# A change to a kernel

A Trainium2 kernel in raw Bass. Each change is traced through the code before it is run; then its result is given, and at the end why.

## The inputs

From the reference program:

~~~python
D_MODEL = 1024
BATCH = 1
SEQ = 512
DEPTH = 2
DEC_BATCH = 1
DEC_SEQ = 256
PAST_LEN = 128
N_MIXERS = 2
N_A = (DEPTH + 1) // 2
N_B = DEPTH // 2
CHUNK = 64
EPS = 1e-6
MLSTM_HEADS = 4
MLSTM_QK = D_MODEL // 2
MLSTM_V = D_MODEL
MLSTM_DK = MLSTM_QK // MLSTM_HEADS
MLSTM_DV = MLSTM_V // MLSTM_HEADS
MLSTM_IN = 2 * MLSTM_QK + 2 * MLSTM_V + 4 * MLSTM_HEADS
M_INIT = -1e30
GLA_HEADS = 4
GLA_K = D_MODEL // 2
GLA_V = D_MODEL
GLA_DK = GLA_K // GLA_HEADS
GLA_DV = GLA_V // GLA_HEADS
GLA_RANK = 16
GLA_TAU = 16.0
GLA_IN = 2 * GLA_K + 2 * GLA_V + 2 * GLA_RANK
D_FF = ((8 * D_MODEL // 3 + 255) // 256) * 256
kernel_name = "bidir_mlstm_gla_hybrid_encoder"
_drawn_inputs = setup_inputs
def setup_inputs(seed: int = 0) -> dict:
    key = jax.random.key(seed)
    ks = jax.random.split(key, 20)
    f32 = jnp.float32
    nrm = lambda k, s, sc: jax.random.normal(k, s, f32) * sc
    gate_offset = jnp.repeat(jnp.array([0.0, 3.0, 0.0, 3.0], f32), MLSTM_HEADS)
    return {
        "x_prompt": nrm(ks[0], (BATCH, SEQ, D_MODEL), 1.0),
        "x_sample": nrm(ks[1], (DEC_BATCH, DEC_SEQ, D_MODEL), 1.0),
        "norm_mix_g": 1.0 + nrm(ks[2], (DEPTH, D_MODEL), 0.02),
        "norm_ffn_g": 1.0 + nrm(ks[3], (DEPTH, D_MODEL), 0.02),
        "norm_final_g": 1.0 + nrm(ks[4], (D_MODEL,), 0.02),
        "mlstm_w_in": nrm(ks[5], (N_A, D_MODEL, MLSTM_IN), D_MODEL ** -0.5),
        "mlstm_b_gate": gate_offset + nrm(ks[6], (N_A, 4 * MLSTM_HEADS), 0.1),
        "mlstm_head_g": 1.0 + nrm(ks[7], (N_A, MLSTM_V), 0.02),
        "mlstm_w_out": nrm(ks[8], (N_A, MLSTM_V, D_MODEL), MLSTM_V ** -0.5),
        "gla_w_in": nrm(ks[9], (N_B, D_MODEL, GLA_IN), D_MODEL ** -0.5),
        "gla_w_a2": nrm(ks[10], (N_B, 2, GLA_RANK, GLA_K), GLA_RANK ** -0.5),
        "gla_b_a": nrm(ks[11], (N_B, 2, GLA_K), 0.1),
        "gla_head_g": 1.0 + nrm(ks[12], (N_B, GLA_V), 0.02),
        "gla_w_out": nrm(ks[13], (N_B, GLA_V, D_MODEL), GLA_V ** -0.5),
        "ffn_w_gu": nrm(ks[14], (DEPTH, D_MODEL, 2 * D_FF), D_MODEL ** -0.5),
        "ffn_w_down": nrm(ks[15], (DEPTH, D_FF, D_MODEL), D_FF ** -0.5),
    }
def setup_inputs(seed=0):
    import zlib
    import numpy as np
    out = dict(_drawn_inputs(seed))
    spreads = {}
    factors = {'norm_ffn_g': 2.774,
     'norm_final_g': 2.872,
     'mlstm_head_g': 3.997,
     'gla_b_a': 2.954,
     'gla_head_g': 6.312}
    for name, (base, spread) in spreads.items():
        noise = np.random.default_rng([zlib.crc32(name.encode()), seed]).standard_normal(out[name].shape)
        drawn = base * np.exp(spread * noise) if base else spread * noise
        out[name] = __import__('jax').numpy.asarray(drawn.astype(out[name].dtype))
    for name, factor in factors.items():
        out[name] = (out[name] * factor).astype(out[name].dtype)
    return out
~~~

## The kernel

This version passes the check below. Parts that the changes do not touch are left out, as marked.

~~~python
from contextlib import ExitStack
import concourse.bass as bass
from concourse import mybir
F32 = mybir.dt.float32
F32R = mybir.dt.float32r
ALU = mybir.AluOpType
ACT = mybir.ActivationFunctionType
P = 128
SEQS = (512, 256)
T = sum(SEQS)
HT = T // 2
TT = T // P
D = 1024
KC = D // P
NH = 4
DK = 128
DV = 256
QK = NH * DK
DFF = 2816
W = 256
EPS = 1e-6
M_INIT = -1e30
GLA_TAU = 16.0
RANK = 16
PIVOT = P // 2 - 1
BLOCKS = (8, 8, 6)
PAIRS = 25
# ... lines 28 to 34 stand in the diff
LAST_T = (3, 3, 3, 3, 5, 5)
OUTS = [(0, 0), (0, 1), (0, 2), (0, 3), (1, 3), (1, 2), (1, 1), (1, 0), (0, 4), (0, 5), (1, 5), (1, 4)]
TURN_AT, SCORES_AT = (4, 6), 7
OUT_BANKS = [6 + i % 2 for i in range(12 * NH)]
GATE_BANK = 4
MAXIMA_AT = (1, 4, 8)
MAXIMA_BANKS = [(7, 6, 5)] + [(5, 5, 5)] * (NH - 1)
# ... lines 42 to 46 left out
KEY_BANK = (7, 3)
# ... lines 48 to 61 left out
def build(nc, x_prompt, x_sample, norm_mix_g, norm_ffn_g, norm_final_g,
# ... lines 63 to 65 left out
    w_in = [w[0].rearrange("(k p) n -> p k n", p=P) for w in (mlstm_w_in, gla_w_in)]
# ... lines 67 to 69 left out
    with ExitStack() as ctx:
        def sb(name, shape, dt=F32, to=ctx):
            return to.enter_context(nc.sbuf_tensor(name, shape, dt))
        def sem(name):
            return ctx.enter_context(nc.semaphore(name))
# ... lines 75 to 80 left out
        xT = sb("xT", [P, KC, T])
# ... lines 82 to 91 left out
        raw, w_hi, w_lo = zip(slot_0, slot_1)
        decay, hs_m = (decay_0, decay_1), (hs_m0, hs_m1)
        x_keep = nc.dram_tensor("x_keep", [P, KC, T], F32).ap()
        ht = sb("ht", [P, 4, HT])
# ... lines 96 to 100 left out
        rstd = sb("rstd", [P, 2, HT])
        sq_sum = sb("sq_sum", [P, 2, HT])
# ... lines 103 to 107 left out
        ones = sb("ones", [P, P])
        ident = sb("ident", [P, P])
        with ExitStack() as r:
            vec_rows = sb("vec_rows", [64, P], F32, r)
            cols = sb("cols", [P, TT, 100], F32, r)
            gate_raw = sb("gate_raw", [P, KC, 2 * RANK], F32, r)
        w_a2 = sb("w_a2", [96, 2, QK], F32R)
        vec = sb("vec", [P, 64])
        gate_bias = sb("gate_bias", [P, 1])
# ... lines 117 to 119 left out
        eps_col = sb("eps_col", [P, 1])
        x_sq = sb("x_sq", [P, TT])
        rms = sb("rms", [P, 2, TT])
# ... lines 123 to 125 left out
        h_hi = sb("h_hi", [P, KC, T], F32R)
        h_lo = sb("h_lo", [P, KC, T], F32R)
        state = sb("state", [P, 2, DV])
        hs_g = [sb("hs_g0", [P, TT, DV]), hs_g1]
# ... lines 130 to 132 left out
        HV = 2 * T + TT * (DV + 1)
        HR = -(-HV // 4) * 4
        with ExitStack() as r:
            xs = sb("xs", [P, TT, D], F32, r)
# ... lines 137 to 142 left out
        with ExitStack() as r:
            g_hi = sb("g_hi", [P, KC, P], F32R, r)
            g_lo = sb("g_lo", [P, KC, P], F32R, r)
            with ExitStack() as r2:
                g_pre = sb("g_pre", [100, T], F32, r2)
                g_soft = sb("g_soft", [100, T], F32, r2)
                g_log = sb("g_log", [64, T], F32, r2)
                g_cum = sb("g_cum", [64, T], F32, r2)
                g_cols = sb("g_cols", [P, T], F32, r2)
            with ExitStack() as r2:
                sg = sb("sg", [P, 4, HT], F32, r2)
                at = sb("at", [P, 4, HT], F32, r2)
                w_a2_raw = sb("w_a2_raw", [96, 2, QK], F32, r2)
        o_gate = sb("o_gate", [P, KC, T])
        bank = [ctx.enter_context(nc.psum_tensor(f"bank{i}", [P, 512], F32)) for i in range(8)]
        q_of = [qkv[:, h, 0:T] for h in range(NH)]
        k_of = [qkv[:, h, T:2 * T] for h in range(NH)]
        v_all = qkv[:, :, 2 * T:HV].rearrange("p h (t n) -> p h t n", t=TT)
        y_hi = [y_parts[:, c // 2, (c % 2) * T:(c % 2 + 1) * T] for c in range(KC)]
        y_lo = [y_parts[:, c // 2, (2 + c % 2) * T:(3 + c % 2) * T] for c in range(KC)]
# ... lines 163 to 169 stand in the diff
        y_stored = sem("y_stored")
        x_kept = sem("x_kept")
        x_back = [sem(f"x_back{i}") for i in range(4)]
        consts = sem("consts")
        vec_t, vec_ready = sem("vec_t"), sem("vec_ready")
# ... lines 175 to 181 stand in the diff
        ht_ready, hi_ready, lo_ready = sem("ht_ready"), sem("hi_ready"), sem("lo_ready")
        gw_zero, gw_hi, gw_lo = sem("gw_zero"), sem("gw_hi"), sem("gw_lo")
        gate_mm, gate_rows = sem("gate_mm"), sem("gate_rows")
        gate_act, gate_dve = sem("gate_act"), sem("gate_dve")
        cols_t, cols_ready = sem("cols_t"), sem("cols_ready")
        v_ones = sem("v_ones")
        a_hi_done, a_ready = sem("a_hi_done"), sem("a_ready")
        st_ready, cm_ready, exp_done, mask_done, p_ready = (
            sem("st_ready"), sem("cm_ready"), sem("exp_done"), sem("mask_done"), sem("p_ready"))
        pv_ready, den_step, fin_done = sem("pv_ready"), sem("den_step"), sem("fin_done")
# ... lines 192 to 197 left out
        a_mm, a_taken, a_masked, a_summed = sem("a_mm"), sem("a_taken"), sem("a_masked"), sem("a_summed")
        a2_zero, a2_split, rows_hi = sem("a2_zero"), sem("a2_split"), sem("rows_hi")
        kt_ready, kt_taken, u_ready, first_state, state_step = (
            sem("kt_ready"), sem("kt_taken"), sem("u_ready"), sem("first_state"), sem("state_step"))
        o_mm = sem("o_mm")
        gate_done = sem("gate_done")
        fin_scaled, last_sq, tok_sum, rms_done, rms_inv, fin_t = (
            sem("fin_scaled"), sem("last_sq"), sem("tok_sum"), sem("rms_done"), sem("rms_inv"), sem("fin_t"))
        fin_copied = [sem(f"fin_copied{i}") for i in range(2)]
        halves = [slice(0, HT), slice(HT, T)]
# ... lines 208 to 233 stand in the diff
                sp.dma_start(gate_bias[at_p:at_p + 4, :],
                             mlstm_b_gate[0, c:c + 4].rearrange("(p a) -> p a", a=1)).then_inc(bias_loaded, 16)
            def keep_x(L):
                sp.wait_ge(ht_ready, NORM_S[2 * L] + 16)
                sp.dma_start(x_keep[:, :, :], xT[:, :, :]).then_inc(x_kept, 16)
            def bring_x(n):
                sp.dma_start(xT[:, 2 * n:2 * n + 2, :], x_keep[:, 2 * n:2 * n + 2, :]).then_inc(x_back[n], 16)
            def load_gate(L, h):
                n = 2 * (PAIRS * L + PO) + h
                sp.wait_ge(w_lo_ready, n if h else n - 1)
# ... lines 244 to 302 left out
        def _(pe):
            def mm(out, lhsT, rhs, start, stop):
                return nc.tensor.matmul(out, lhsT, rhs, start=start, stop=stop)
            def side_by_side(groups, parts, half, kdim, before=None, k_from=0, k_end=True):
                r_hi, r_lo = parts
                lasts = []
                for k in range(k_from, kdim):
                    if before is not None:
                        before(k)
                    r0, r1 = r_hi(k)[:, halves[half]], r_lo(k)[:, halves[half]]
                    end = k == kdim - 1 and k_end
                    for out, wh, wl in groups:
                        mm(out, wh(k), r0, k == 0, False)
                        mm(out, wh(k), r1, False, False)
                        last = mm(out, wl(k), r0, False, end)
                        if end:
                            lasts.append(last)
                return lasts
            h_of = (lambda k: h_hi[:, k, :]), (lambda k: h_lo[:, k, :])
            y_of = (lambda k: y_hi[k]), (lambda k: y_lo[k])
            a_of = (lambda k: a_hi[:, k, :]), (lambda k: a_lo[:, k, :])
            def tile_begin(q, s):
                pe.wait_ge(w_lo_ready, 2 * q + s + 1)
                pe.wait_ge(taken[s], 4 * q)
            def of_tile(s, g):
                cs = slice(g % 2 * P, (g % 2 + 1) * P)
                return bank[4 * s + g][:, 0:HT], lambda k: w_hi[s][:, k, cs], lambda k: w_lo[s][:, k, cs]
            def tile_group(s, g, parts, kdim, before=None):
                last, = side_by_side([of_tile(s, g)], parts, g // 2, kdim, before)
                last.then_inc(mm_done[s], 1)
            def tile_seq(q, s, parts, kdim, before=(None,) * 4, hook=None):
                hook = hook or {}
                tile_begin(q, s)
                for g in range(4):
                    tile_group(s, g, parts, kdim, before[g])
# ... lines 338 to 347 stand in the diff
                    pe.wait_ge(lo_ready, NORM_S[e] + 8 * half + k + 1)
                return before
# ... lines 350 to 374 stand in the diff
                return before
            def first_out(L, g, k0, k1):
                for last in side_by_side([of_tile(0, g)], y_of, g // 2, k1, y_before(L, g // 2), k0, k1 == KC):
                    last.then_inc(mm_done[0], 1)
            def gate_filler(q0):
                at = [0]
                def fill(n):
                    for _ in range(n):
                        unit, step = divmod(at[0], 3 * KC)
                        h, g = divmod(unit, 4)
                        k, part = divmod(step, 3)
                        if step == 0:
# ... lines 387 to 390 left out
                            else:
                                before = unit - 1
                                pe.wait_ge(taken[before // 4 % 2], 4 * (q0 + PO + before // 8) + before % 4 + 1)
                        cs = slice(g % 2 * P, (g % 2 + 1) * P)
# ... lines 395 to 486 left out
            def gla(q0):
# ... lines 488 to 604 left out
                pe.wait_ge(taken[1], 4 * (q0 + POUT))
                pe.wait_ge(a_taken, 3 * NH)
                return lambda g: turn(NH - 1, g, 4 + g)
# ... lines 608 to 643 stand in the diff
                    pe.wait_ge(a2_split, 2)
                    pe.wait_ge(taken[0], 4 * (q0 + PK) + 4)
                    logit(0, 0, 0, 3)
                    pe.wait_ge(taken[1], 4 * (q0 + PK) + 4)
                    logit(0, 0, 1, 7)
                for i in range(2):
                    for s in range(2):
                        tile_begin(i + q0 + PVAL, s)
                        for t in range(TT):
                            out = bank[4 * s + t // 2][:, (t % 2) * W:(t % 2 + 1) * W]
                            ts = slice(t * P, (t + 1) * P)
                            for k in range(KC):
                                mm(out, h_hi[:, k, ts], w_hi[s][:, k, :], k == 0, False)
                                mm(out, h_lo[:, k, ts], w_hi[s][:, k, :], False, False)
                                last = mm(out, h_hi[:, k, ts], w_lo[s][:, k, :], False, k == KC - 1)
# ... lines 659 to 718 left out
                        def before(k):
                            pe.wait_ge(a_ready, f0 + 4 * (k // 2) + 2 * half + k % 2 + 1)
# ... lines 721 to 736 left out
            for half in range(2):
# ... lines 738 to 747 left out
                for t in range(3 * half, 3 * half + 3):
                    for hf in range(2):
# ... lines 750 to 755 left out
                        for c in range(4):
                            last = nc.tensor.transpose(bank[1 + n % 4][:, c * P:(c + 1) * P],
# ... lines 758 to 760 left out
        def _(act):
            def split(q, s, wait=True):
                act.wait_ge(raw_loaded[s], 16 * (q + 1))
                if wait:
                    act.wait_ge(mm_done[s], 4 * q)
                nc.scalar.copy(w_hi[s][:, :, :], raw[s][:, :, :]).then_inc(w_hi_ready, 1)
            def split_gate(L, h):
                n = PAIRS * L + PO
                act.wait_ge(raw_loaded[h % 2], 16 * (n + h // 2 + 1))
                act.wait_ge(mm_done[(h + 1) % 2 if h else 0], 4 * (n + (h + 1) // 2))
                nc.scalar.copy(w_hi[0][:, :, :], raw[0][:, :, :]).then_inc(w_hi_ready, 1)
            def take_gate(L, u):
                h, g = divmod(u, 4)
# ... lines 774 to 780 stand in the diff
            def high(s, out):
                act.wait_ge(ht_ready, s + 1)
                nc.scalar.copy(out, ht[:, s % 4, :]).then_inc(hi_ready, 1)
            def log_exp_table():
                nc.scalar.preload_act_table_set("natural_log_exp_and_others")
            def norm_rstd(e, half):
                act.wait_ge(ss_done, 2 * e + half + 1)
                nc.scalar.activation(rstd[:, half, :], bank[3 * half][:, 0:HT], ACT.Ln,
                                     bias=eps_col[:, 0:1], scale=1.0 / D).then_inc(ln_done, 1)
                act.wait_ge(ln_done, 2 * e + half + 1)
                nc.scalar.activation(rstd[:, half, :], rstd[:, half, :], ACT.Exp, scale=-0.5).then_inc(rstd_done, 1)
            def norm_high(e, half, chunks=range(KC)):
# ... lines 793 to 798 stand in the diff
                norm_rstd(e, 1)
                norm_high(e, 1)
            def y_high(L, h, g):
                high(Y_S[L] + 4 * h + g, y_hi[2 * h + g % 2][:, halves[g // 2]])
            def take(q, s, g, b=None):
                act.wait_ge(mm_done[s], 4 * q + (g + 1))
                return bank[4 * s + g if b is None else b][:, 0:HT]
            def head_norm(h, hs, order, taken):
                for n, t in enumerate(order):
# ... lines 808 to 810 left out
                    nc.scalar.activation(junk[:, :], hs[:, t, :], ACT.Square,
                                         accum_out=head_sq[:, h % 2, t:t + 1]).then_inc(hsq_done, 1)
                act.wait_ge(hsq_done, TT * (h + 1))
                nc.scalar.activation(head_rstd[:, h % 2, :], head_sq[:, h % 2, :], ACT.Ln,
                                     bias=eps_col[:, 0:1], scale=1.0 / DV).then_inc(hln_done, 1)
                act.wait_ge(hln_done, h + 1)
                nc.scalar.activation(head_rstd[:, h % 2, :], head_rstd[:, h % 2, :], ACT.Exp,
                                     scale=-0.5).then_inc(hrstd_done, 1)
# ... lines 819 to 821 left out
            def mlstm():
# ... lines 823 to 842 left out
                for h in range(NH):
# ... lines 844 to 855 left out
                    else:
                        act.wait_ge(mm_done[1], 4 * POUT)
# ... lines 858 to 869 stand in the diff
                    order = (3, 2, 1, 0, 5, 4)
                    head_norm(h, hs_m[h % 2], order,
# ... lines 872 to 875 left out
            def softplus(h, d, out):
                n = 2 * h + d
                act.wait_ge(z_abs, n + 1)
                nc.scalar.activation(out, out, ACT.Exp).then_inc(z_exp, 1)
# ... lines 880 to 897 left out
            def gla():
# ... lines 899 to 936 left out
                for h in range(NH):
# ... lines 938 to 969 left out
                    else:
# ... lines 971 to 977 left out
                        act.wait_ge(mm_done[1], 4 * (PAIRS + POUT))
                        split(PAIRS + POUT, 0)
                        gate_function(1, h)
                        output_norm(h, 1)
                        output_norm(h, 2)
# ... lines 983 to 1015 stand in the diff
                            h = 2 * s + g % 2
                            src = take(q, s, g)
                            dst = (k_of if kind else q_of)[h][:, halves[g // 2]]
                            ins = nc.scalar.mul(dst, src, 1.0 if kind else float(DK) ** -0.5)
                            ins.then_inc(taken[s], 1)
                            if s == 1 and g == 0:
# ... lines 1022 to 1043 stand in the diff
                split(q0 + PVAL, 1)
                take_values(0, 0)
                split(q0 + PVAL + 1, 0)
                take_values(0, 1)
                split(q0 + PVAL + 1, 1)
                if L == 1:
                    exponentials(0, 0)
                    softplus(0, 1, ht[:, 2:4, :])
# ... lines 1052 to 1108 left out
        def _(dve):
            V = nc.vector
            def split(q, s):
                dve.wait_ge(w_hi_ready, 2 * q + s + 1)
                V.tensor_tensor(w_lo[s][:, :, :], raw[s][:, :, :], w_hi[s][:, :, :].bitcast(F32),
                                ALU.subtract).then_inc(w_lo_ready, 1)
# ... lines 1115 to 1121 left out
            def norm_half(e, half, chunks=range(KC)):
                dve.wait_ge(rstd_done, 2 * e + half + 1)
                for c in chunks:
                    s = NORM_S[e] + 8 * half + c
                    ring(s)
                    V.scalar_tensor_tensor(out=ht[:, s % 4, :], in0=xT[:, c, halves[half]], scalar=gain[e][:, c:c + 1],
                                           in1=rstd[:, half, :], op0=ALU.mult, op1=ALU.mult).then_inc(ht_ready, 1)
# ... lines 1129 to 1267 left out
            def gla():
# ... lines 1269 to 1343 left out
                split(PAIRS + POUT, 1)
            V.memset(ones[:, :], 1.0).then_inc(consts, 1)
            V.memset(eps_col[:, :], EPS).then_inc(consts, 1)
            dve.wait_ge(consts, 4)
            V.tensor_tensor(sel[:, :], ident[0:100, 0:36], ident[0:100, 64:100], ALU.add)
# ... lines 1349 to 1389 stand in the diff
                    dve.wait_ge(rows_hi, half + 3)
                    V.tensor_tensor(dst[64:96, :], src[64:96, :], dst[64:96, :].bitcast(F32), ALU.subtract
                                    ).then_inc(gate_rows, 1)
            for L in range(2):
# ... lines 1394 to 1405 stand in the diff
                    dve.wait_ge(gate_act, 3)
                    step(V.scalar_tensor_tensor(out=g_log[0:36, :], in0=g_pre[64:100, :], scalar=0.0,
                                                in1=g_soft[64:100, :], op0=ALU.min, op1=ALU.subtract))
                    dve.wait_ge(gate_dve, 1)
                    for p in (slice(0, 36), slice(32, 36)):
                        for n_s, (a, b) in enumerate(((0, SEQS[0]), (SEQS[0], T))):
                            ts = slice(a, b) if p.start == 0 else slice(b - 1, a - 1 if a else None, -1)
                            step(V.tensor_tensor_scan(g_cum[p, ts], ones[p, 0:1].to_broadcast([p.stop - p.start, b - a]),
                                                      g_log[p, ts], 0.0, ALU.mult, ALU.add))
                        dve.wait_ge(gate_dve, 3 if p.start == 0 else 5)
# ... lines 1416 to 1418 left out
                    for p in (slice(0, 36), slice(32, 36)):
                        for a, b in ((0, SEQS[0]), (SEQS[0], T)):
                            ts = slice(a, b) if p.start == 0 else slice(b - 1, a - 1 if a else None, -1)
                            step(V.tensor_tensor_scan(g_soft[p, ts], ones[p, 0:1].to_broadcast([p.stop - p.start, b - a]),
                                                      g_cols[p, ts], M_INIT, ALU.mult, ALU.max))
                        dve.wait_ge(gate_dve, 8 if p.start == 0 else 10)
                    step(V.tensor_tensor(g_log[0:36, :], g_cum[0:36, :], g_soft[0:36, :], ALU.add))
                    V.memset(rows_m[32:64, :].bitcast(mybir.dt.uint32), 0).then_inc(rows_hi, 1)
                    dve.wait_ge(rows_hi, 1)
                    V.tensor_copy(rows_m[0:36, :], g_soft[0:36, :]).then_inc(rows_hi, 1)
# ... lines 1429 to 1434 stand in the diff
                    log_gates(0, d, flat[:, 0:T], flat[:, T:2 * T], b0_sum[:, d, :])
                    pivots(0, d, b0_sum[:, d, :])
                if L == 1:
                    logits(0, 0, (3, 7), [ht[:, 0, :], ht[:, 1, :]])
# ... lines 1439 to 1542 left out
        def _(pool):
# ... lines 1544 to 1557 left out
            def norm_low(e, half):
                for c in range(KC):
                    low(NORM_S[e] + 8 * half + c, h_lo[:, c, halves[half]], h_hi[:, c, halves[half]])
# ... lines 1561 to 1575 left out
            def causal(ap, d, tiles, done):
                sign = 1 if d == 0 else -1
                pat = [[sign, P]] if tiles == 1 else [[0, tiles], [sign, P]]
                G.affine_select(out=ap, in_=ap, pattern=pat, compare_op=ALU.is_ge, fill=0.0, base=0,
                                channel_multiplier=-sign).then_inc(done, 1)
            def mlstm():
                def masks(h, piece):
                    for k, (d, j) in enumerate(PIECES[piece]):
# ... lines 1584 to 1589 stand in the diff
                    if h + 1 < NH:
                        masks(h + 1, 0)
                        masks(h + 1, 1)
# ... lines 1593 to 1598 stand in the diff
                        y_low(0, h - 1, 2)
                        y_low(0, h - 1, 3)
                for g in range(4):
                    y_low(0, NH - 1, g)
            def gla():
                def scale_qk(h, d):
                    for i, (part, of) in enumerate(((qe, q_of), (ke, k_of))[:2 if h else 1]):
                        pool.wait_ge(e_ready, 6 * h + 3 * d + i + 2)
                        p = part[:, h % 2, d, :]
                        G.tensor_tensor(p, p, of[h], ALU.mult).then_inc(qk_ready, 1)
# ... lines 1609 to 1626 left out
            G.memset(ident[:, :], 0.0).then_inc(sq_mul, 1)
            pool.wait_ge(sq_mul, 1)
            G.affine_select(out=ident[:, :], in_=ident[:, :], compare_op=ALU.not_equal, fill=1.0, base=0,
                            pattern=[[-1, P]], channel_multiplier=1).then_inc(consts, 1)
            G.memset(gate_bias[:, :], 0.0).then_inc(consts, 1)
            G.memset(den[:, :], 0.0).then_inc(a_ready, 4)
# ... lines 1633 to 1640 stand in the diff
                squares(q0 + POUT, 2 * L + 1)
                for b, nb in enumerate(BLOCKS):
                    with pool.Fori(0, nb // 2) as i:
                        q = i + q0 + PGU[b]
                        f = i + (FFP * L + sum(BLOCKS[:b]) // 2)
                        for g in range(4):
                            c = bass.ds(i * 2 + g % 2, 1)
                            hs = halves[g // 2]
                            src = at[:, g:g + 1, :]
# ... lines 1650 to 1678 left out
~~~

## The check

Each version is built for the chip and then run in the instruction-level simulator with its race detector on. The run must end, and the outputs must be finite and agree with the reference within bounds. A version can fail by a data race, a semaphore race, a deadlock, NaN or inf, wrong values, a read of memory that it has not written, or a refusal by the build. The simulator fills memory that was never written with NaN and refuses most reads of bytes that still belong to an earlier tile.

## Change 1, to the kernel above

~~~diff
--- before.py
+++ after.py
@@ -28,7 +28,7 @@
 PQ, PK, PVAL, PO, POUT = 0, 1, 2, 4, 6
 PGU, PDN = (8, 14, 20), (12, 18, 23)
 FFP = sum(BLOCKS) // 2
-X_BANK = [(1, 2, 3, 4, 5, 6, 7, 1), (5, 6, 7, 2, 3, 5, 6, 7)]
+RING = (2, 3, 5, 6)
 NORM_S = (0, 32, 48, 80)
 Y_S = (16, 64)
 FIRST_T = (0, 0, 0, 0, 4, 4)
@@ -163,7 +163,8 @@
         gain = [vec[:, 8 * e:8 * e + 8] for e in range(5)]
         head_g = [vec[:, 40:48], vec[:, 48:56]]
         b_a = vec[:, 56:64]
-        x_loaded = [sem(f"x_loaded{t}") for t in range(TT)]
+        x_loaded = [sem(f"x_loaded{i}") for i in range(4)]
+        first_raw, first_hi, first_lo = sem("first_raw"), sem("first_hi"), sem("first_lo")
         vec_loaded, bias_loaded, a2_loaded = sem("vec_loaded"), sem("bias_loaded"), sem("a2_loaded")
         gate_w_loaded = sem("gate_w_loaded")
         raw_loaded = [sem(f"raw_loaded{s}") for s in range(2)]
@@ -175,7 +176,7 @@
         w_hi_ready, w_lo_ready = sem("w_hi_ready"), sem("w_lo_ready")
         mm_done = [sem(f"mm_done{s}") for s in range(2)]
         taken = [sem(f"taken{s}") for s in range(2)]
-        x_t, x_taken = sem("x_t"), sem("x_taken")
+        x_t, rcol_done, gate_scaled, o_scaled = sem("x_t"), sem("rcol_done"), sem("gate_scaled"), sem("o_scaled")
         x_sq_done, x_diag = sem("x_sq_done"), sem("x_diag")
         sq_mul, sq_acc = sem("sq_mul"), sem("sq_acc")
         ss_done, ln_done, rstd_done = sem("ss_done"), sem("ln_done"), sem("rstd_done")
@@ -208,26 +209,21 @@
         block = ctx.enter_context(nc.Block())
         @block.sync
         def _(sp):
-            def load_x(t):
-                src = x_prompt[0, t * P:(t + 1) * P, :] if t < 4 else x_sample[0, (t - 4) * P:(t - 3) * P, :]
-                sp.dma_start(xs[:, t, :], src).then_inc(x_loaded[t], 16)
-            load_x(0)
-            load_x(1)
-            load_x(2)
-            srcs = [norm_mix_g[0], norm_ffn_g[0], norm_mix_g[1], norm_ffn_g[1], norm_final_g,
-                    mlstm_head_g[0], gla_head_g[0]]
-            for i, src in enumerate(srcs):
-                sp.dma_start(vec_rows[8 * i:8 * i + 8, :], src.rearrange("(c p) -> c p", p=P)).then_inc(vec_loaded, 16)
-            sp.dma_start(vec_rows[56:64, :], gla_b_a[0].rearrange("d (h p) -> (d h) p", p=P)).then_inc(vec_loaded, 16)
+            def load_x(half, part):
+                cs = slice(512 * part, 512 * (part + 1))
+                for t in range(3 * half, 3 * half + 3):
+                    src = x_prompt[0, t * P:(t + 1) * P, cs] if t < 4 else x_sample[0, (t - 4) * P:(t - 3) * P, cs]
+                    sp.dma_start(xs[:, t, cs], src).then_inc(x_loaded[2 * half + part], 16)
             def load_w(q, s, src, wait=True):
                 if wait:
                     sp.wait_ge(w_lo_ready, 2 * q + s - 1)
                 sp.dma_start(raw[s][:, 0:src.shape[1], :], src).then_inc(raw_loaded[s], 16)
-            sp.dma_start(gate_raw[:, :, 0:16], w_in[0][:, :, 3072:3088]).then_inc(gate_w_loaded, 16)
-            load_w(0, 0, w_in[0][:, :, 0:W], wait=False)
-            load_x(3)
-            load_x(4)
-            load_x(5)
+            load_x(0, 0)
+            sp.dma_start(raw[0][:, 0:4, :], w_in[0][:, 0:4, 0:W]).then_inc(first_raw, 16)
+            load_x(0, 1)
+            sp.dma_start(raw[0][:, 4:8, :], w_in[0][:, 4:8, 0:W]).then_inc(raw_loaded[0], 16)
+            load_x(1, 0)
+            load_x(1, 1)
             load_w(0, 1, w_in[0][:, :, W:2 * W], wait=False)
             sp.wait_ge(consts, 4)
             for at_p, c in ((0, 0), (32, 8), (64, 4), (96, 12)):
@@ -338,10 +334,7 @@
                     if g in hook:
                         hook[g]()
             def sum_squares(e, half):
-                if e == 0:
-                    pe.wait_ge(x_diag, 3 * (half + 1))
-                else:
-                    pe.wait_ge(sq_acc, 16 * e - 2 + 2 * half)
+                pe.wait_ge(sq_acc, 16 * e - 2 + 2 * half)
                 mm(bank[3 * half][:, 0:HT], ones[:, :], sq_sum[:, half, :], True, True).then_inc(ss_done, 1)
             def parts_of(e, half):
                 def before(k):
@@ -350,25 +343,60 @@
             pe.wait_ge(consts, 4)
             pe.wait_ge(vec_loaded, 16 * 8)
             nc.tensor.transpose(bank[7][:, 0:64], vec_rows[:, :], ident[0:64, 0:64]).then_inc(vec_t, 1)
-            def x_chunks(half):
+            def x_chunk(i):
+                half, c = divmod(i, 8)
+                pe.wait_ge(x_loaded[2 * half + c // 4], 48)
+                if i >= 4:
+                    pe.wait_ge(ht_ready, i - 3)
                 for t in range(3):
-                    pe.wait_ge(x_loaded[3 * half + t], 16)
-                for c in range(KC):
-                    j = 8 * half + c
-                    if j == 6:
+                    last = nc.tensor.transpose(bank[RING[i % 4]][:, t * P:(t + 1) * P],
+                                               xs[:, 3 * half + t, c * P:(c + 1) * P], ident[:, :])
+                last.then_inc(x_t, 1)
+            def spread_rstd(half):
+                pe.wait_ge(x_diag, 3 * (half + 1))
+                if half:
+                    pe.wait_ge(rstd_done, 1)
+                mm(bank[7][:, 0:HT], ones[:, :], sq_sum[:, half, :], True, True).then_inc(ss_done, 1)
+            def opening():
+                def gates(half):
+                    return bank[4 + half][:, 0:HT], lambda k: g_hi[:, k, :], lambda k: g_lo[:, k, :]
+                def before_0(k):
+                    if k:
+                        for i in {1: (4,), 2: (5,), 3: (6,), 4: (7,), 5: (8, 9), 6: (10, 11), 7: (12, 13)}[k]:
+                            x_chunk(i)
+                    if k == 7:
                         pe.wait_ge(vec_ready, 1)
-                    if j == 7:
-                        pe.wait_ge(x_taken, 1)
-                    if half:
-                        pe.wait_ge(x_taken, max(8, j - 4))
-                    for t in range(3):
-                        last = nc.tensor.transpose(bank[X_BANK[half][c]][:, t * P:(t + 1) * P],
-                                                   xs[:, 3 * half + t, c * P:(c + 1) * P], ident[:, :])
-                    last.then_inc(x_t, 1)
-                    if j == 3:
-                        sum_squares(0, 0)
-            x_chunks(0)
-            x_chunks(1)
+                        spread_rstd(0)
+                    if k == 4:
+                        pe.wait_ge(w_lo_ready, 1)
+                    pe.wait_ge(lo_ready, k + 1)
+                def before_1(k):
+                    if k == 3:
+                        spread_rstd(1)
+                    pe.wait_ge(lo_ready, 8 + k + 1)
+                for i in range(4):
+                    x_chunk(i)
+                pe.wait_ge(gw_lo, 2)
+                pe.wait_ge(first_lo, 1)
+                lasts = side_by_side([of_tile(0, 0), of_tile(0, 1), gates(0)], h_of, 0, KC, before_0)
+                lasts[2].then_inc(gate_mm, 1)
+                for last in lasts[:2]:
+                    last.then_inc(mm_done[0], 1)
+                pe.wait_ge(gate_scaled, 1)
+                x_chunk(14)
+                x_chunk(15)
+                tile_begin(0, 1)
+                tile_group(1, 0, h_of, KC)
+                pe.wait_ge(ht_ready, 16)
+                lasts = side_by_side([of_tile(0, 2), of_tile(0, 3), gates(1)], h_of, 1, KC, before_1)
+                lasts[2].then_inc(gate_mm, 1)
+                for last in lasts[:2]:
+                    last.then_inc(mm_done[0], 1)
+                pe.wait_ge(gate_scaled, 2)
+                tile_group(1, 1, h_of, KC)
+                tile_group(1, 2, h_of, KC)
+                pe.wait_ge(rstd_done, 2)
+                tile_group(1, 3, h_of, KC)
             def y_before(L, half):
                 def before(k):
                     pe.wait_ge(lo_ready, Y_S[L] + 4 * (k // 2) + 2 * half + k % 2 + 1)
@@ -608,36 +636,26 @@
             for L in range(2):
                 q0 = PAIRS * L
                 e = 2 * L
-                pe.wait_ge(gw_lo, L + 2)
-                def gates_and(half, gs=()):
+                def gates_and(half, gs):
                     gates = (bank[4 + half][:, 0:HT], lambda k: g_hi[:, k, :], lambda k: g_lo[:, k, :])
-                    of_half = parts_of(e, half)
-                    def before(k):
-                        if L == 0 and half == 0 and k == 2:
-                            pe.wait_ge(x_taken, 13)
-                            sum_squares(0, 1)
-                        of_half(k)
-                    lasts = side_by_side([gates] + [of_tile(0, g) for g in gs], h_of, half, KC, before)
+                    lasts = side_by_side([gates] + [of_tile(0, g) for g in gs], h_of, half, KC, parts_of(e, half))
                     lasts[0].then_inc(gate_mm, 1)
                     for last in lasts[1:]:
                         last.then_inc(mm_done[0], 1)
-                tile_begin(q0, 0)
                 if L == 0:
-                    pe.wait_ge(x_taken, 8)
-                    pe.wait_ge(ln_done, 1)
-                gates_and(0, (0, 1))
-                if L == 1:
+                    opening()
+                else:
+                    pe.wait_ge(gw_lo, 3)
+                    tile_begin(q0, 0)
+                    gates_and(0, (0, 1))
                     sum_squares(e, 1)
-                tile_begin(q0, 1)
-                pe.wait_ge(gate_rows, 2 * L + 1)
-                tile_group(1, 0, h_of, KC)
-                if L == 0:
-                    pe.wait_ge(x_taken, 16)
-                    pe.wait_ge(ln_done, 2)
-                gates_and(1, (2, 3))
-                pe.wait_ge(gate_rows, 2 * L + 2)
-                for g in range(1, 4):
-                    tile_group(1, g, h_of, KC)
+                    tile_begin(q0, 1)
+                    pe.wait_ge(gate_rows, 3)
+                    tile_group(1, 0, h_of, KC)
+                    gates_and(1, (2, 3))
+                    pe.wait_ge(gate_rows, 4)
+                    for g in range(1, 4):
+                        tile_group(1, g, h_of, KC)
                 for s in range(2):
                     tile_seq(q0 + PK, s, h_of, KC)
                 if L == 1:
@@ -774,7 +792,10 @@
                 src = take(PAIRS * L + PO + h // 2, h % 2, g, GATE_BANK)
                 nc.scalar.copy(o_gate[:, 2 * h + g % 2, halves[g // 2]], src).then_inc(taken[h % 2], 1)
             def gate_function(L, h):
-                act.wait_ge(taken[h % 2], 4 * (PAIRS * L + PO + h // 2 + 1))
+                if L:
+                    act.wait_ge(taken[h % 2], 4 * (PAIRS + PO + h // 2 + 1))
+                else:
+                    act.wait_ge(o_scaled, 2 * (h + 1))
                 o = o_gate[:, 2 * h:2 * h + 2, :]
                 nc.scalar.activation(o, o, ACT.Silu if L else ACT.Sigmoid).then_inc(gate_done, 1)
                 log_exp_table()
@@ -793,6 +814,7 @@
                 for c in chunks:
                     high(NORM_S[e] + 8 * half + c, h_hi[:, c, halves[half]])
             def norm(e, q):
+                log_exp_table()
                 norm_rstd(e, 0)
                 norm_high(e, 0)
                 split(q, 1)
@@ -858,12 +880,12 @@
                         split(POUT, 0)
                         y_high(0, h - 1, 0)
                         y_high(0, h - 1, 1)
-                    gate_function(0, h)
                     if more:
                         decays(h + 1, 2)
                     if h:
                         y_high(0, h - 1, 2)
                         y_high(0, h - 1, 3)
+                    gate_function(0, h)
                     if more:
                         take_gate(0, 4 * h + 4)
                         take_gate(0, 4 * h + 5)
@@ -983,33 +1005,77 @@
                 split(PAIRS + POUT, 1)
                 for g in range(4):
                     y_high(1, NH - 1, g)
-            def input_squares(half):
-                for t in range(3 * half, 3 * half + 3):
-                    act.wait_ge(x_loaded[t], 16)
-                    if t:
-                        act.wait_ge(x_sq_done, t)
-                    nc.scalar.activation(w_hi[1][:, 0:D // W, :], xs[:, t, :].rearrange("p (k n) -> p k n", n=W),
-                                         ACT.Square, accum_out=x_sq[:, t:t + 1]).then_inc(x_sq_done, 1)
+            for i, src in enumerate([norm_mix_g[0], None, norm_ffn_g[0], norm_mix_g[1], norm_ffn_g[1], norm_final_g,
+                                     mlstm_head_g[0], gla_head_g[0], gla_b_a[0]]):
+                if i == 1:
+                    act.dma_start(gate_raw[:, :, 0:16], w_in[0][:, :, 3072:3088]).then_inc(gate_w_loaded, 16)
+                    continue
+                e = i - (i > 1)
+                src = src.rearrange("(c p) -> c p", p=P) if i < 8 else src.rearrange("d (h p) -> (d h) p", p=P)
+                act.dma_start(vec_rows[8 * e:8 * e + 8, :], src).then_inc(vec_loaded, 16)
+            def x_high(i):
+                half, c = divmod(i, 8)
+                act.wait_ge(ht_ready, i + 1)
+                nc.scalar.mul(h_hi[:, c, halves[half]], xT[:, c, halves[half]], gain[0][:, c:c + 1]
+                              ).then_inc(hi_ready, 1)
+            def input_square(t):
+                junk_x = o_gate[:, :, :].rearrange("p k n -> p (k n)")[:, t * D:(t + 1) * D]
+                act.wait_ge(x_loaded[2 * (t // 3)], 48)
+                act.wait_ge(x_loaded[2 * (t // 3) + 1], 48)
+                nc.scalar.activation(junk_x, xs[:, t, :], ACT.Square, accum_out=x_sq[:, t:t + 1]).then_inc(x_sq_done, 1)
+            def token_rstd(half):
+                ts = slice(3 * half, 3 * half + 3)
+                act.wait_ge(x_sq_done, 3 * (half + 1))
+                nc.scalar.activation(rms[:, 0, ts], x_sq[:, ts], ACT.Ln, bias=eps_col[:, 0:1], scale=1.0 / D
+                                     ).then_inc(ln_done, 1)
+                act.wait_ge(ln_done, half + 1)
+                nc.scalar.activation(rms[:, 0, ts], rms[:, 0, ts], ACT.Exp, scale=-0.5).then_inc(rcol_done, 1)
+            log_exp_table()
             act.wait_ge(consts, 4)
-            input_squares(0)
+            act.wait_ge(vec_ready, 1)
+            x_high(0)
+            x_high(1)
+            act.wait_ge(first_raw, 16)
+            nc.scalar.copy(w_hi[0][:, 0:4, :], raw[0][:, 0:4, :]).then_inc(first_hi, 1)
             act.wait_ge(gate_w_loaded, 16)
             act.wait_ge(gw_zero, 1)
             for a in range(2):
                 src = gate_raw[:, :, 8 * a:8 * a + 8].rearrange("p k (b r) -> p k b r", b=2)
                 dst = g_hi[:, :, :].rearrange("p k (b a r) -> p k b a r", b=2, a=2)[:, :, :, a, 0:4]
                 nc.scalar.copy(dst, src).then_inc(gw_hi, 1)
-            norm_rstd(0, 0)
-            split(0, 0, wait=False)
-            norm_high(0, 0, range(4))
-            input_squares(1)
-            norm_high(0, 0, range(4, 8))
-            act.wait_ge(x_sq_done, TT)
+            x_high(2)
+            x_high(3)
+            x_high(4)
+            act.wait_ge(raw_loaded[0], 16)
+            nc.scalar.copy(w_hi[0][:, 4:8, :], raw[0][:, 4:8, :]).then_inc(w_hi_ready, 1)
+            for i in range(3):
+                x_high(5 + i)
+                input_square(i)
+            token_rstd(0)
+            x_high(8)
+            x_high(9)
             split(0, 1, wait=False)
-            norm_rstd(0, 1)
-            norm_high(0, 1)
+            for i in range(3):
+                x_high(10 + 2 * i)
+                x_high(11 + 2 * i)
+                input_square(3 + i)
+            token_rstd(1)
             for L in range(2):
                 q0 = PAIRS * L
-                for kind in range(2):
+                if L == 0:
+                    split(1, 0)
+                    act.wait_ge(gate_rows, 2)
+                    nc.scalar.activation(g_soft[64:100, :], g_pre[64:100, :], ACT.Abs).then_inc(gate_act, 1)
+                    act.wait_ge(gate_act, 1)
+                    nc.scalar.activation(g_soft[64:100, :], g_soft[64:100, :], ACT.Exp, scale=-1.0).then_inc(gate_act, 1)
+                    act.wait_ge(gate_act, 2)
+                    nc.scalar.activation(g_soft[64:100, :], g_soft[64:100, :], ACT.Ln,
+                                         bias=ones[64:100, 0:1]).then_inc(gate_act, 1)
+                    split(1, 1)
+                    split(2, 0)
+                    act.wait_ge(gate_dve, 11)
+                    nc.scalar.activation(g_cols[64:100, :], g_log[0:36, :], ACT.Exp, scale=-1.0).then_inc(gate_act, 1)
+                for kind in range(2 * L):
                     q = q0 + kind
                     for s in range(2):
                         for g in range(4):
@@ -1022,22 +1088,19 @@
                                 split(q + 1, 0)
                     if kind == 0:
                         split(q + 1, 1)
-                if L == 0:
-                    act.wait_ge(gate_rows, 2)
-                    nc.scalar.activation(g_soft[64:100, :], g_pre[64:100, :], ACT.Abs).then_inc(gate_act, 1)
-                    act.wait_ge(gate_act, 1)
-                    nc.scalar.activation(g_soft[64:100, :], g_soft[64:100, :], ACT.Exp, scale=-1.0).then_inc(gate_act, 1)
-                    act.wait_ge(gate_act, 2)
-                    nc.scalar.activation(g_soft[64:100, :], g_soft[64:100, :], ACT.Ln,
-                                         bias=ones[64:100, 0:1]).then_inc(gate_act, 1)
-                    act.wait_ge(gate_dve, 11)
-                    nc.scalar.activation(g_cols[64:100, :], g_log[0:36, :], ACT.Exp, scale=-1.0).then_inc(gate_act, 1)
                 if L == 1:
                     log_exp_table()
                     softplus(0, 0, ht[:, 2:4, :])
                 def take_values(i, s):
                     for g in range(3):
                         act.wait_ge(mm_done[s], 4 * (q0 + PVAL + i) + (g + 1 + (g == 2)))
+                        if L == 0:
+                            for t in range(2 * g, 2 * g + 2):
+                                last = nc.scalar.mul(v_all[:, 2 * i + s, t, 0:DV],
+                                                     bank[4 * s + g][:, (t % 2) * DV:(t % 2 + 1) * DV],
+                                                     rms[:, 0, t:t + 1])
+                            last.then_inc(taken[s], 2 if g == 2 else 1)
+                            continue
                         nc.scalar.copy(v_all[:, 2 * i + s, 2 * g:2 * g + 2, 0:DV],
                                        bank[4 * s + g][:, :].rearrange("p (t n) -> p t n", t=2)
                                        ).then_inc(taken[s], 2 if g == 2 else 1)
@@ -1349,41 +1412,71 @@
             dve.wait_ge(vec_t, 1)
             V.tensor_copy(vec[:, :], bank[7][:, 0:64]).then_inc(vec_ready, 1)
             dve.wait_ge(vec_ready, 1)
-            def input_sums(half):
+            def x_chunk(i):
+                half, c = divmod(i, 8)
+                dve.wait_ge(x_t, i + 1)
+                V.tensor_copy(xT[:, c, halves[half]], bank[RING[i % 4]][:, 0:HT]).then_inc(ht_ready, 1)
+            def x_low(i):
+                dve.wait_ge(ht_ready, i + 1)
+                dve.wait_ge(hi_ready, i + 1)
+                V.scalar_tensor_tensor(out=h_lo[:, i, halves[0]], in0=xT[:, i, halves[0]], scalar=gain[0][:, i:i + 1],
+                                       in1=h_hi[:, i, halves[0]].bitcast(F32), op0=ALU.mult, op1=ALU.subtract
+                                       ).then_inc(lo_ready, 1)
+            def diagonal(half):
+                dve.wait_ge(rcol_done, half + 1)
                 for t in range(3):
-                    dve.wait_ge(x_sq_done, 3 * half + t + 1)
                     V.tensor_scalar(sq_sum[:, half, t * P:(t + 1) * P], ident[:, :],
-                                    x_sq[:, 3 * half + t:3 * half + t + 1], None, ALU.mult).then_inc(x_diag, 1)
-            def input_chunks(half, chunks=range(KC)):
-                for c in chunks:
-                    dve.wait_ge(x_t, 8 * half + c + 1)
-                    V.tensor_copy(xT[:, c, halves[half]], bank[X_BANK[half][c]][:, 0:HT]).then_inc(x_taken, 1)
-            input_sums(0)
-            input_chunks(0)
+                                    rms[:, 0, 3 * half + t:3 * half + t + 1], None, ALU.mult).then_inc(x_diag, 1)
+            def take_rstd(half):
+                dve.wait_ge(ss_done, half + 1)
+                V.tensor_copy(rstd[:, half, :], bank[7][:, 0:HT]).then_inc(rstd_done, 1)
+                dve.wait_ge(rstd_done, half + 1)
+            def take_scaled(kind, s, g):
+                dve.wait_ge(mm_done[s], 4 * kind + (g + 1))
+                dst = (k_of if kind else q_of)[2 * s + g % 2][:, halves[g // 2]]
+                V.scalar_tensor_tensor(out=dst, in0=bank[4 * s + g][:, 0:HT], scalar=1.0 if kind else float(DK) ** -0.5,
+                                       in1=rstd[:, g // 2, :], op0=ALU.mult, op1=ALU.mult).then_inc(taken[s], 1)
+            x_chunk(0)
+            x_chunk(1)
+            x_low(0)
+            x_chunk(2)
+            x_low(1)
+            dve.wait_ge(first_hi, 1)
+            V.tensor_tensor(w_lo[0][:, 0:4, :], raw[0][:, 0:4, :], w_hi[0][:, 0:4, :].bitcast(F32), ALU.subtract
+                            ).then_inc(first_lo, 1)
             for a in range(2):
                 dve.wait_ge(gw_hi, a + 1)
                 src = gate_raw[:, :, 8 * a:8 * a + 8].rearrange("p k (b r) -> p k b r", b=2)
                 hi = g_hi[:, :, :].rearrange("p k (b a r) -> p k b a r", b=2, a=2)[:, :, :, a, 0:4]
                 lo = g_lo[:, :, :].rearrange("p k (b a r) -> p k b a r", b=2, a=2)[:, :, :, a, 0:4]
                 V.tensor_tensor(lo, src, hi.bitcast(F32), ALU.subtract).then_inc(gw_lo, 1)
-            dve.wait_ge(x_taken, 8)
-            norm_half(0, 0, range(4))
-            input_chunks(1, range(3))
-            split(0, 0)
-            norm_half(0, 0, range(4, 6))
-            input_chunks(1, range(3, 5))
-            input_sums(1)
-            norm_half(0, 0, range(6, 8))
-            input_chunks(1, range(5, 8))
-            dve.wait_ge(x_taken, 16)
+            x_chunk(3)
+            x_low(2)
+            x_low(3)
+            x_chunk(4)
+            dve.wait_ge(w_hi_ready, 1)
+            V.tensor_tensor(w_lo[0][:, 4:8, :], raw[0][:, 4:8, :], w_hi[0][:, 4:8, :].bitcast(F32), ALU.subtract
+                            ).then_inc(w_lo_ready, 1)
+            x_low(4)
+            for i in range(5, 8):
+                x_chunk(i)
+                x_low(i)
+            diagonal(0)
+            for i in range(8, 12):
+                x_chunk(i)
             split(0, 1)
-            norm_half(0, 1, range(4))
+            x_chunk(12)
+            x_chunk(13)
+            take_rstd(0)
             def gates_taken(L, half):
                 dve.wait_ge(gate_mm, 2 * L + half + 1)
                 if L == 0:
+                    pre = g_pre[0:100, halves[half]]
+                    V.tensor_tensor(pre, bank[4 + half][0:100, 0:HT], rstd[0:100, half, :], ALU.mult
+                                    ).then_inc(gate_scaled, 1)
                     dve.wait_ge(bias_loaded, 64)
-                    V.tensor_scalar(g_pre[0:100, halves[half]], bank[4 + half][0:100, 0:HT],
-                                    gate_bias[0:100, 0:1], None, ALU.add).then_inc(gate_rows, 1)
+                    dve.wait_ge(gate_scaled, half + 1)
+                    V.tensor_scalar(pre, pre, gate_bias[0:100, 0:1], None, ALU.add).then_inc(gate_rows, 1)
                 else:
                     src, dst = bank[4 + half][:, 0:HT], rows_g[:, halves[half]]
                     V.tensor_copy(dst, src[0:96, :]).then_inc(rows_hi, 1)
@@ -1394,12 +1487,21 @@
                 q0 = PAIRS * L
                 if L == 0:
                     gates_taken(0, 0)
-                    norm_half(0, 1, range(4, 8))
-                gates_taken(L, 1)
-                split(q0 + 1, 0)
-                split(q0 + 1, 1)
-                split(q0 + 2, 0)
-                if L == 0:
+                    x_chunk(14)
+                    x_chunk(15)
+                    diagonal(1)
+                    take_rstd(1)
+                    dve.wait_ge(x_sq_done, TT)
+                    take_scaled(0, 0, 0)
+                    take_scaled(0, 0, 1)
+                    take_scaled(0, 1, 0)
+                    gates_taken(0, 1)
+                    take_scaled(0, 0, 2)
+                    take_scaled(0, 0, 3)
+                    split(1, 0)
+                    for g in range(1, 4):
+                        take_scaled(0, 1, g)
+                    split(1, 1)
                     def step(ins):
                         ins.then_inc(gate_dve, 1)
                     one = ones[0:36, 0:1]
@@ -1429,6 +1531,16 @@
                     dve.wait_ge(rows_hi, 2)
                     V.tensor_tensor(rows_m[64:100, :], g_soft[0:36, :], rows_m[0:36, :].bitcast(F32), ALU.subtract)
                     V.memset(v_all[:, :, :, DV:DV + 1], 1.0).then_inc(v_ones, 1)
+                    for g in range(4):
+                        take_scaled(1, 0, g)
+                    split(2, 0)
+                    for g in range(4):
+                        take_scaled(1, 1, g)
+                else:
+                    gates_taken(1, 1)
+                    split(q0 + 1, 0)
+                    split(q0 + 1, 1)
+                    split(q0 + 2, 0)
                 def first_gates(d):
                     flat = ht[:, :, :].rearrange("p a n -> p (a n)")
                     minus_abs(0, d, flat[:, 0:T], flat[:, T:2 * T])
@@ -1584,6 +1696,11 @@
                         pool.wait_ge(exp_done, 12 * h + 4 * piece + k + 1)
                         c = OFF[d, j] + (0 if d == 0 else span(d, j)[1] - P)
                         causal(decay[h % 2][:, d, c:c + P], d, 1, mask_done)
+                def scale_gate(h):
+                    pool.wait_ge(taken[h % 2], 4 * (PO + h // 2 + 1))
+                    for c in range(2 * h, 2 * h + 2):
+                        G.tensor_tensor(o_gate[:, c, :], o_gate[:, c, :], rstd[:, :, :].rearrange("p a n -> p (a n)"),
+                                        ALU.mult).then_inc(o_scaled, 1)
                 for piece in range(3):
                     masks(0, piece)
                 for h in range(NH):
@@ -1593,6 +1710,7 @@
                     if h:
                         y_low(0, h - 1, 0)
                         y_low(0, h - 1, 1)
+                    scale_gate(h)
                     if h + 1 < NH:
                         masks(h + 1, 2)
                     if h:
@@ -1633,8 +1751,16 @@
             G.memset(g_cols[:, :], 0.0)
             G.memset(g_hi[:, :, :].bitcast(mybir.dt.uint32), 0)
             G.memset(g_lo[:, :, :].bitcast(mybir.dt.uint32), 0).then_inc(gw_zero, 1)
-            for half in range(2):
-                norm_low(0, half)
+            pool.wait_ge(lo_ready, 8)
+            for c in range(KC):
+                pool.wait_ge(ht_ready, 8 + c + 1)
+                pool.wait_ge(hi_ready, 8 + c + 1)
+                G.tensor_scalar(ht[:, c % 4, :], xT[:, c, halves[1]], gain[0][:, c:c + 1], None, ALU.mult
+                                ).then_inc(sq_mul, 1)
+                sq_steps[0] += 1
+                pool.wait_ge(sq_mul, sq_steps[0])
+                G.tensor_tensor(h_lo[:, c, halves[1]], ht[:, c % 4, :], h_hi[:, c, halves[1]].bitcast(F32),
+                                ALU.subtract).then_inc(lo_ready, 1)
             for L in range(2):
                 q0 = PAIRS * L
                 (gla if L else mlstm)()
~~~

### Trace

1. Hunks in diff order.
 - Constants: X_BANK gives way to RING = (2, 3, 5, 6).
 - Semaphores: x_loaded shrinks to 4; first_raw/hi/lo, rcol_done, gate_scaled and o_scaled arrive; x_taken goes.
 - SP: x arrives in 512-column parts, and the first weight tile in two halves. Vector and gate-weight DMAs move to ACT.
 - PE: sum_squares loses its e == 0 arm. x_chunk, spread_rstd (bank 7) and opening (banks 0, 1, 4, then 2, 3, 5, with 4 to 7 for the second tile) are new.
 - ACT: gate_function waits on o_scaled; x_high, input_square (junk in o_gate) and token_rstd are new; values are scaled by rms.
 - DVE: x copies, x_low, diagonal, take_rstd, take_scaled; gates multiplied by rstd.
 - Pool: h_lo of half 1, and scale_gate.

2. Loads. load_x(half, part) issues three DMAs onto x_loaded[2 * half + part], so 48 means all three landed. PE chunk i waits `x_loaded[2 * half + c // 4], 48`: chunk 0 uses semaphore 0, chunk 7 semaphore 1, chunk 15 semaphore 3. No partial count is trusted. ACT posts vec_loaded for i = 0 and 2 to 8, eight DMAs, 128, matching `pe.wait_ge(vec_loaded, 16 * 8)`. Row index e runs 0, 1, ..., 7, with gla_b_a in rows 56:64.

3. First weight tile. raw[0] chunks 0:4 signal first_raw and chunks 4:8 signal raw_loaded[0] = 16, the total that q = 0 had before. ACT copies after each; DVE waits first_hi, then w_hi_ready 1. PE waits first_lo before k = 0 and w_lo_ready 1 at k = 4. Each half of the operand is written before its first matmul.

4. Ring. Could transpose i overwrite a chunk not yet copied? Chunk 4 goes to bank 2 after `ht_ready, i - 3` = 1, which is DVE's copy of chunk 0. Chunk 11 (bank 6) waits 8, the copy of chunk 7. Chunk 15 waits 12. Half 0's accumulations sit in banks 0, 1 and 4, outside the ring. Banks 2, 3 and 5 are taken by half 1 only after `pe.wait_ge(ht_ready, 16)`, so the ring is drained.

5. Bank 7. It first holds the vec transpose; spread_rstd(0) comes after vec_ready 1, spread_rstd(1) after rstd_done 1, and tile (1, 3) after rstd_done 2. Bank 4 is reused by tile (1, 0) after gate_scaled 1, bank 5 after gate_scaled 2. Those reuses are ordered.

6. Could the opening lock up? At k = 7 PE issues chunks 12 and 13, then spread_rstd(0) waits x_diag 3. DVE's diagonal(0) follows x_low(7), needing rcol_done 1; ACT's token_rstd(0) follows x_high(7) and input_square(2), which need only chunk 7 and loaded x. Chunk 7 was issued at k = 4. DVE's chunks 12 and 13 are already issued before take_rstd(0) is reached. For half 1, x_diag 6 needs x chunks 14 and 15, issued after gate_scaled 1, which DVE gives before copying them. The loop has no cycle in the printed lines.

7. lo_ready has two incrementing engines. DVE makes counts 1 to 8; Pool begins with `pool.wait_ge(lo_ready, 8)` and makes 9 to 16. Thus a count names one producer. The initial value of sq_steps is in left-out lines and is not guessed.

8. xs is read by input_square and by the transposes. If q_of shares its released bytes, DVE's take_scaled needs both done: x_chunk(15) waits x_t 16 and `dve.wait_ge(x_sq_done, TT)` precedes the first take_scaled. Both readers are covered.

9. Junk destination: `junk_x = o_gate[...][:, t * D:(t + 1) * D]`. The size fits: 8 * 768 = 6144 = 6 * 1024 elements. But which bytes are these? The allocation reads `with ExitStack() as r:` g_hi, g_lo, then two nested r2 scopes, and after r has closed, `o_gate = sb("o_gate", [P, KC, T])`. Per partition g_hi is 8 * 128 * 4 = 4096 bytes and g_lo 4096. The first r2 scope is 5 * 3072 = 15360, the second 6144 + 6144 + 4096 = 16384. The region is 8192 + 16384 = 24576 bytes, and o_gate is 8 * 768 * 4 = 24576 bytes, exactly the released space. A scope's exit frees its tensors, so o_gate lies over g_hi, g_lo, g_pre, g_soft and the rest.

10. Mapped onto that layout, input_square(0) writes bytes 0 to 4095, all of g_hi; input_square(1) all of g_lo; input_square(2) bytes 8192 to 12287, g_pre and the start of g_soft; the later ones g_soft, g_log, g_cum and g_cols. The removed code used w_hi[1] as junk, outside this region.

11. Are g_hi's readers finished by then? ACT copies gate weights into g_hi, then runs x_high(2) to x_high(4), the second weight half, x_high(5), and input_square(0). Its waits are x_loaded[0] and [1] at 48, plus the earlier `act.wait_ge(ht_ready, 6)` of x_high(5). Chunk 5 is transposed in before_0(2), so only the matmuls of k = 0 and 1 precede it on PE. The gate group `lambda k: g_hi[:, k, :]` reads g_hi at k = 2 to 7, and again for half 1. At k = 5 PE waits lo_ready 6, which follows x_high(5), not input_square(0). No wait joins the write to the reads of k = 2 to 5.

12. Does anything close it later? At k = 6 lo_ready 7 needs x_high(6), behind input_square(0) on the ACT queue, so those reads come after the overwrite and take squares of x in place of gate weights. gates(1) reads g_hi and g_lo entirely from junk, and nothing rewrites either between. input_square(1) likewise lands on g_lo while k = 6 may still be reading it. Pool's memset of g_cols also shares bytes with input_square(5), whose elements start at byte 20480.

13. Remaining places. o_gate's later use is ordered: scale_gate waits taken at 4 * (PO + h // 2 + 1), and two increments per head match `o_scaled, 2 * (h + 1)`. Pool's operands there are all SBUF. take_scaled has one PSUM input and rstd in SBUF, legal for VectorE. The v scale uses rms token columns written by token_rstd on the same engine, with DVE's diagonal between them.

14. Weighing. The overlay of o_gate on g_hi/g_lo is fixed by the scopes, and the missing order between ACT's junk write and PE's reads of k = 2 to 5 holds on every schedule. Wrong gate values would follow, but the unordered write and reads on the same SBUF bytes come first. The expected result is a data race between input_square and the gate matmuls.

Verdict before the run: it fails with a data race (chance of passing: 6 in 100).

### Result

The version read memory that it had not written, or went out of bounds.

~~~text
RuntimeError: Attempt to read data for sbuf tensor g_hi (id: 61) accessed memory that's potentially conflicting with
  - o_gate (line 72, 
~~~

## Trying a fix

Step 9 found the overlay, steps 11 and 12 the missing order. `g_hi` (id 61) is the tensor PE reads; line 72, where the message is cut, is `sb`'s allocation of `o_gate`. The repair needs idle, permanent junk space: `hs_g[0]` holds 1536 elements, so six squares must share 1024.

~~~diff
--- before.py
+++ after.py
@@ -1020,5 +1020,7 @@
                               ).then_inc(hi_ready, 1)
             def input_square(t):
-                junk_x = o_gate[:, :, :].rearrange("p k n -> p (k n)")[:, t * D:(t + 1) * D]
+                junk_x = hs_g[0][:, :, :].rearrange("p k n -> p (k n)")[:, 0:D]
+                if t:
+                    act.wait_ge(x_sq_done, t)
                 act.wait_ge(x_loaded[2 * (t // 3)], 48)
                 act.wait_ge(x_loaded[2 * (t // 3) + 1], 48)
~~~

No square touches the gate weights or gate rows any more. Each `x_sq_done` wait names an earlier square on the same queue, so overwrites are ordered without a new cycle, and DVE's wait for `TT` precedes the layers. That `hs_g0` is idle until `gla()` is likely, since left-out lines hold its uses. Later faults, hidden by the early stop, remain possible, chiefly around the new scaling in `mlstm()`. Chance of passing: 76 in 100.

The patched version passed the check.

The run confirms that moving the junk output to `hs_g[0]` cures the fault; it was not run on a chip. The patch gives up only the separate destinations: each square now waits for the previous one. That `hs_g0` is idle was a guess at left-out lines. "DVE's wait for `TT` precedes the layers" is false: it stands inside `L == 0`, after `gates_taken(0, 0)`, though before the first `take_scaled`.

## Why change 1 failed

The deciding rule is the check's: most reads through one tensor's name of bytes that have since been written through another's are refused, a matmul's among them. `x_low(6)` waits for `hi_ready` 7, which `x_high(6)` gives behind `input_square(0)` on ACT's queue, so the reads of `g_hi` at k = 6 and 7 and in all of `gates(1)` come after the overwrite on every schedule. The message names the tensor but not the instruction, so which read was refused is not shown. Before the change, the squares went to `w_hi[1]`, outside the released scope.

A chip would be harmed (not run): the code makes the gate matmul use squares of x as weights.

The trace in hindsight. Steps 9 to 12 found the overlay and the reads, so the cause was right. Step 14 went wrong in what it expected of the pair: it weighed only a race where it says that "the unordered write and reads on the same SBUF bytes come first". The lack of a wait is constant, but whether the reads at k = 2 to 5 fall before or after the square depends on timing. Step 12 had also shown reads that are ordered: k = 6 reads come "after the overwrite". That read is ordered, so it is no race; it falls under the check's clause that the simulator "refuses most reads of bytes that still belong to an earlier tile". Step 14 should have weighed a refused read too.

Step 12's last point, `input_square(5)` on the bytes of `g_cols`, is a second overwrite: Pool's memset comes before `gw_zero`, for which ACT waits, so the square overwrites the zeros rather than racing with them. Whether those zeros matter to a later read rests on left-out lines. The patched version does not have this overwrite, since no square writes `o_gate`.

To carry over. When scratch output moves to a tensor allocated after a scope closed, map its bytes onto the scope's tensors and look for later reads under the old names. Most reads ordered after the overwrite, with nothing rewriting the bytes under the old name between, are refused on every schedule. An unordered one is a race, and it may be refused too where it happens to come after the overwrite.
